# A change to a kernel

A Trainium2 kernel in raw Bass. Each change is traced through the code before it is run; then its result is given, and at the end why.

## The inputs

From the reference program:

~~~python
D_MODEL = 1024
BATCH = 1
SEQ = 1024
DEPTH = 1
DEC_BATCH = 8
DEC_SEQ = 4
PAST_LEN = 2048
PAGE_SIZE = 128
CONV_CH = 512
CONV_W = 31
N_HEADS = 8
HEAD_DIM = 64
N_KV = 2
Q_PER_KV = N_HEADS // N_KV
ROPE_DIM = HEAD_DIM // 4
ROPE_THETA = 500000.0
CMP_BLOCK = 64
SEL_BLOCK = CMP_BLOCK
N_SEL = 16
WINDOW = 512
WIN_BLOCK = 128
CMP_HID = 2 * HEAD_DIM
D_MIX = CONV_CH + N_HEADS * HEAD_DIM
COL_Q = N_HEADS * HEAD_DIM
COL_KV = 2 * N_KV * HEAD_DIM
COL_GATE = 3 * N_HEADS
D_IN = 2 * CONV_CH + COL_Q + 3 * COL_KV + COL_GATE
N_GROUPS = 4
EXPERTS_PER_GROUP = 8
N_EXPERTS = N_GROUPS * EXPERTS_PER_GROUP
TOP_K = 2
D_EXPERT = 512
MOE_CHUNK = 128
RMS_EPS = 1e-6
LN_EPS = 1e-5
NEG_INF = -1e30
ATT_SCALE = HEAD_DIM ** -0.5
kernel_name = 'hymba_conformer_nsa_hmoe_step'
~~~

The reference program's inputs, by name, type and shape:

~~~text
x_prompt: float32 [1, 1024, 1024]
x_sample: float32 [8, 4, 1024]
cache_cmp_kv: float32 [1, 160, 128, 2, 2, 64]
cache_sel_kv: float32 [1, 160, 128, 2, 2, 64]
state_win_kv: float32 [1, 8, 512, 2, 2, 64]
state_conv: float32 [1, 8, 30, 512]
page_table: int32 [8, 16]
ln1: float32 [1, 1024]
w_in: float32 [1, 1024, 2328]
conv_dw_w: float32 [1, 31, 512]
conv_dw_b: float32 [1, 512]
conv_ln_g: float32 [1, 512]
conv_ln_b: float32 [1, 512]
cmp_pos_emb: float32 [1, 64, 2, 64]
w_cmp_k1: float32 [1, 64, 64, 128]
w_cmp_k2: float32 [1, 128, 64]
w_cmp_v1: float32 [1, 64, 64, 128]
w_cmp_v2: float32 [1, 128, 64]
out_norm_conv: float32 [1, 512]
out_norm_att: float32 [1, 512]
w_out: float32 [1, 1024, 1024]
ln2: float32 [1, 1024]
w_router_group: float32 [1, 1024, 4]
w_router_expert: float32 [1, 1024, 32]
w_exp_gate: float32 [1, 32, 1024, 512]
w_exp_up: float32 [1, 32, 1024, 512]
w_exp_down: float32 [1, 32, 512, 1024]
ln_final: float32 [1024]
~~~

## The kernel

This version passes the check below. Parts that the changes do not touch are left out, as marked.

~~~python
from contextlib import ExitStack
import concourse.bass as bass
import numpy as np
from concourse import mybir
ALU = mybir.AluOpType
ACT = mybir.ActivationFunctionType
AX = mybir.AxisListType
F32 = mybir.dt.float32
I32 = mybir.dt.int32
U32 = mybir.dt.uint32
P = 128
D = 1024
SEQ = 1024
NB, NS = 8, 4
PAST = 2048
PAGE = 128
CH, TAPS = 512, 31
# ... lines 18 to 20 left out
KT_ = D // P
TILES = 9
NQ = 8
TOKENS = SEQ + NB * NS
# ... lines 25 to 30 left out
PAGES = PAST // PAGE
HALF = 4 * PAGES
EXPERTS, GROUPS, DE = 32, 4, 512
ROUNDS = EXPERTS
COLS = 2 * ROUNDS
# ... lines 36 to 92 left out
        self.eng, self.sem, self.count = eng, sem, count
# ... lines 94 to 97 left out
def build(nc, a):
    _, const_at, const_small = const_table()
    with ExitStack() as ctx:
        arena = ctx.enter_context(nc.sbuf_tensor("arena", [P, 52884], F32))
        ints = ctx.enter_context(nc.sbuf_tensor("ints", [P, 4 * ROUNDS + 5], I32))
        page_row = ctx.enter_context(nc.sbuf_tensor("page_row", [1, NB * PAGES], I32))[:]
        row_ints = page_row
        ps = ctx.enter_context(nc.psum_tensor("ps", [P, 8, 512], F32))
        scratch_h = nc.dram_tensor("scratch_h", [TOKENS, D], F32, kind="Internal").ap()
# ... lines 107 to 109 left out
        def sem(name):
            if name not in semaphores:
                semaphores[name] = nc.alloc_semaphore(name)
            return semaphores[name]
# ... lines 114 to 122 left out
        def flat(off, n):
            return arena[:, off:off + n]
# ... lines 125 to 129 left out
        A3 = take(4656)
# ... lines 131 to 133 left out
        def con(name, n=P):
            o, w = const_at[name]
            return CON[:n, o:o + w]
        ident = con("ident")
# ... lines 138 to 184 left out
        left = [[(c, j) for j in range(TAPS)] for c in range(2)]
# ... lines 186 to 195 left out
        def load_pages(eng, cache, places, into, event, part=slice(0, 256)):
# ... lines 197 to 200 left out
        with nc.Block() as block:
            @block.sync
            def _(sp):
# ... lines 204 to 209 left out
                for t in range(TILES):
                    sp.dma_start(x_all[:rows(t), t, :], x_rows[t]).then_inc(sem(f"x_in{t}"), 16)
                    if t == 1:
                        sp.dma_start(CON, a["consts"][:, 0:const_small]).then_inc(sem("const_in"), 16)
                        sp.dma_start(gain[:, 0:D], a["ln1"].partition_broadcast(P)).then_inc(sem("ln1_in"), 16)
# ... lines 215 to 321 left out
            def _(act):
                chain = Chain(act, sem("act_chain"), count["act"])
                def moments(t):
# ... lines 325 to 330 left out
                    act.activation(sd[:n, t:t + 1], ms[:n, t:t + 1], ACT.Sqrt,
                                   bias=con("eps")[:n, 0:1]).then_inc(sem("sd_ready"), 1)
# ... lines 333 to 419 left out
            def _(dve):
                chain = Chain(dve, sem("dve_chain"), count["dve"])
                def normed(t):
# ... lines 423 to 427 left out
                    dve.scalar_tensor_tensor(xn[:n, t % 2, :], x_all[:n, t, :], rstd[:n, t:t + 1],
                                             gain[:n, 0:D], ALU.mult, ALU.mult).then_inc(sem("xn_ready"), 1)
# ... lines 430 to 472 left out
                def sample_taps(c):
# ... lines 474 to 478 left out
                    dve.sem_inc(sem("sample_tapped"), 1)
# ... lines 480 to 566 left out
        def cmp_pages(eng, q, odd):
            if q < 2:
                places = first_places[q, odd]
            else:
                places = page_places(eng, a["cache_cmp"], (2 * q + odd) * PAGES)
# ... lines 572 to 579 left out
        with nc.Block() as block:
# ... lines 581 to 648 left out
            def _(act):
# ... lines 650 to 655 left out
                act.activation(csd, mv[:, :, 1], ACT.Sqrt, bias=con("eps")[:, 1:2]).then_inc(sem("conv_sd"), 1)
# ... lines 657 to 667 left out
                act.activation(csd, css, ACT.Sqrt, bias=con("eps")[:, 0:1]).then_inc(sem("conv_sd"), 1)
# ... lines 669 to 793 left out
        with nc.Block() as block:
# ... lines 795 to 800 left out
            def _(pe):
# ... lines 802 to 808 left out
                def turn_blocks(i):
# ... lines 810 to 812 left out
                    pe.transpose(ps[:, 2, 0:P], cmp_s[:, i % 3, :], ident).then_inc(sem("cmp_p_turned"), 1)
# ... lines 814 to 861 left out
                def turn(h):
                    m = keys(h // 2)
                    pe.wait_ge(sem("exp_done"), h + 1)
                    for c in range(first_chunk[h], first_chunk[h + 1]):
                        _, o, n = chunk_list[c]
                        bank_free("chunk", c)
                        for j in range(n):
                            mm = pe.transpose(ps[:, turn_bank("chunk", c), j * P:(j + 1) * P],
                                              probs_of(h, m)[:, (o + j) * P:(o + j + 1) * P], ident)
                        mm.then_inc(sem("turned"), 1)
                def values(p):
                    i, w, r = pairs[p]
                    first, m = span(i, w)
                    last = first_chunk[2 * p + 2] - 1
                    pe.wait_ge(sem("pT_act"), copied_by("act", last))
                    pe.wait_ge(sem("pT_dve"), copied_by("dve", last))
                    if r == 0 and p > 0:
                        pe.wait_ge(sem("out_copied"), p // R)
                    for j in range(m):
                        for g in range(KV):
                            mm = pe.matmul(ps[64 * g:64 * g + 64, 6, r * P:(r + 1) * P],
                                           vals[:, first + j, w, 64 * g:64 * g + 64],
                                           pT[:, (2 * p + g) % 3, j * P:(j + 1) * P],
                                           start=(j == 0), stop=(j == m - 1), tile_position=(0, 64 * g))
                    mm.then_inc(sem("valued"), 1)
                def turn_back(tile, w):
# ... lines 888 to 890 left out
                    for r in range(R):
                        mm = pe.transpose(ps[:, turn_bank("back", b), r * P:(r + 1) * P], outT[:, r * P:(r + 1) * P], ident)
# ... lines 893 to 919 left out
            def _(pool):
                for b in range(2):
                    places = page_places(pool, a["cache_sel"], HALF + b * PAGES)
                    if b == 1:
                        pool.wait_ge(sem("block_v_ready"), 1)
                    load_pages(pool, a["cache_sel"], places, lambda q: early_keys(b, q), f"sel_keys{b}", slice(0, P))
# ... lines 926 to 973 left out
            def _(dve):
                chain = Chain(dve, sem("dve_chain"), count["dve"])
                chain(dve.tensor_scalar(cmp_add, con("cmp_ok"), -NEG, NEG, ALU.mult, ALU.add))
# ... lines 977 to 981 left out
                for i in range(NQ + 1):
                    if i < NQ:
# ... lines 984 to 988 left out
                        add = cmp_add[:, PBLK * i:PBLK * i + PBLK].unsqueeze(1).unsqueeze(1)\
                            .to_broadcast([P, KV, R, PBLK])
# ... lines 991 to 994 left out
                        dve.tensor_tensor(s, s, st[:, 0:8].unsqueeze(2).to_broadcast([P, 8, PBLK]),
                                          ALU.subtract).then_inc(sem("cmp_scored_dve"), 1)
                    if i >= 1:
# ... lines 998 to 1004 left out
                        if P * k < CMP - 1:
                            ok = con("cmp_ok")[:, PBLK * k:PBLK * k + PBLK].unsqueeze(1).to_broadcast([P, 8, PBLK])
                            ins = dve.tensor_tensor(s, s, ok, ALU.mult)
                        chain(ins)
                        dve.tensor_tensor(s, s, st[:, 8:16].unsqueeze(2).to_broadcast([P, 8, PBLK]), ALU.mult)\
                           .then_inc(sem("cmp_probs"), 1)
                def maximum(p):
# ... lines 1012 to 1014 left out
                    for g in range(KV):
                        h = 2 * p + g
                        s = scores(p, g)
                        if w == WIN and i >= 4:
                            dve.tensor_tensor(s[:, 0:P], s[:, 0:P], con("low"), ALU.add)
                        chain(dve.tensor_tensor(s[:, (m - 1) * P:m * P], s[:, (m - 1) * P:m * P], con("causal"),
# ... lines 1021 to 1023 left out
                def combine(i, w):
# ... lines 1025 to 1028 left out
                    chain(dve.tensor_tensor(weighted.rearrange("p (g r d) -> p r g d", g=KV, r=R),
                                            ps[:, turn_bank("back", 2 * i + w), :]
                                            .rearrange("p (r g d) -> p r g d", r=R, g=KV),
                                            st[:, 8:16].rearrange("p (g r) -> p r g", g=KV).unsqueeze(3)
                                            .to_broadcast([P, R, KV, HD]), ALU.mult))
# ... lines 1034 to 1052 left out
        s_sel = [flat(A3 + 2080 * half, PAST + 32) for half in range(2)]
# ... lines 1054 to 1056 left out
        r5 = [A3 + 4160]
# ... lines 1058 to 1068 left out
        att_g = gain[:, D:D + 512]
# ... lines 1070 to 1073 left out
        OUT_BANK = (4, 5)
# ... lines 1075 to 1086 left out
        with nc.Block() as block:
            @block.sync
            def _(sp):
# ... lines 1090 to 1095 left out
                places = page_places(sp, a["cache_sel"], HALF + 2 * PAGES)
                sp.wait_ge(sem("s_scored"), 4)
                load_pages(sp, a["cache_sel"], places, lambda q: pages[:, 2 * PAGES + q, 0:P], "sel_keys2", slice(0, P))
                places = page_places(sp, a["cache_sel"], HALF)
# ... lines 1100 to 1102 left out
                load_pages(sp, a["cache_sel"], places, lambda q: pages[:, q, 0:P], "sel_values0", slice(P, 2 * P))
                places = page_places(sp, a["cache_sel"], HALF + 3 * PAGES)
# ... lines 1105 to 1107 left out
                load_pages(sp, a["cache_sel"], places, lambda q: pages[:, 3 * PAGES + q, P:2 * P], "sel_values3",
                           slice(P, 2 * P))
            @block.gpsimd
            def _(pool):
                places = page_places(pool, a["cache_sel"], HALF + 3 * PAGES)
                pool.wait_ge(sem("s_scored"), 4)
                load_pages(pool, a["cache_sel"], places, lambda q: pages[:, 3 * PAGES + q, 0:P], "sel_keys3", slice(0, P))
                places = page_places(pool, a["cache_sel"], HALF + 2 * PAGES)
                load_pages(pool, a["cache_sel"], places, lambda q: spare_values[:, P * q:P * q + P], "sel_values2",
                           slice(P, 2 * P))
                places = page_places(pool, a["cache_sel"], HALF + PAGES)
                load_pages(pool, a["cache_sel"], places, lambda q: pages[:, PAGES + q, 0:P], "sel_values1",
                           slice(P, 2 * P))
            @block.tensor
            def _(pe):
                def by_batch(half, bank, at, n, right, last=True):
                    for b in range(4):
                        mm = pe.matmul(ps[32 * b:32 * b + 32, bank, at:at + n], q_diag[:, 4 * half + b, :], right(b),
                                       start=True, stop=True, tile_position=(0, 32 * b))
                    return mm
                def small_scores():
# ... lines 1129 to 1133 left out
                    for half in range(2):
                        mm = pe.matmul(ps[:, ROW_BANK, 24 * half:24 * half + 24],
                                       con("pick_token", NB * NS)[:, P * half:P * half + P],
# ... lines 1137 to 1151 left out
                def importance():
                    pe.wait_ge(sem("s_cmp_normed"), 1)
                    for part in range(2):
                        for half in range(2):
                            o = 64 * part + 32 * half
                            mm = pe.matmul(ps[o:o + 32, RANK_BANK, 0:SBLK], con("of_query"), s_cmp[:, half, :],
                                           start=True, stop=True, tile_position=(0, o))
                    mm.then_inc(sem("importance"), 1)
                def spread_flags():
                    pe.wait_ge(sem("ranked"), 1)
                    pe.matmul(ps[:, RANK_BANK, 64:128], con("to_query"), flags, start=True, stop=True)\
                      .then_inc(sem("flags_spread"), 1)
                def turn(half, n):
                    if n < 4:
                        pe.wait_ge(sem("s_exp"), 3 * half + n // 2 + 1)
                        for j in range(4):
                            mm = pe.transpose(ps[:, turned_to[n], j * P:(j + 1) * P],
                                              s_sel[half][:, (4 * n + j) * P:(4 * n + j + 1) * P], ident)
                    elif n == 4:
                        pe.wait_ge(sem("s_exp"), 3 * half + 3)
                        for j in range(4):
                            mm = pe.transpose(ps[:, turned_to[n], j * P:(j + 1) * P], s_win[half][:, j * P:(j + 1) * P],
                                              ident)
                    else:
                        if half:
                            pe.wait_ge(sem("sample_out_copied"), 1)
                        pe.transpose(ps[:32, turned_to[n], 0:P], s_sel[half][:, PAST:PAST + 32], ident)
                        pe.transpose(ps[:32, turned_to[n], P:2 * P], s_win[half][:, 512:544], ident)
                        mm = pe.transpose(ps[:32, turned_to[n], 2 * P:3 * P], s_cmp[:, half, :], ident)
# ... lines 1181 to 1184 left out
                def values(half, at, terms):
                    for k, (left, right) in enumerate(terms):
                        for b in range(4):
                            o = slice(32 * b, 32 * b + 32)
                            mm = pe.matmul(ps[o, OUT_BANK[half], at:at + P], left[:, o], right(b), start=(k == 0),
                                           stop=(k == len(terms) - 1), tile_position=(0, 32 * b))
# ... lines 1191 to 1205 left out
                def turn_rows(half):
                    pe.wait_ge(sem("combined_rows"), half + 1)
                    pe.transpose(ps[:, ROW_BANK, 0:P], sample_rows, ident).then_inc(sem("sampled_turned"), 1)
# ... lines 1209 to 1229 left out
                for r in range(R):
                    mm = pe.transpose(ps[:32, ROW_BANK, r * P:(r + 1) * P], att_sT[:, r, :], ident)
                mm.then_inc(sem("sample_turned"), 1)
            def copy_turned_half(eng, copy, name, half):
                for n in range(6):
                    if turned_copier[n] == name:
                        eng.wait_ge(sem("s_turned"), 6 * half + n + 1)
                        bank = ps[:, turned_to[n], :].rearrange("p (s n) -> p s n", n=P)
                        if n == 5:
                            ins = copy(spT[:32, OWN_SEL:OWN_SEL + 3, :], bank[:32, 0:3])
                        else:
                            ins = copy(spT[:, 4 * n:4 * n + 4, :], bank)
                        ins.then_inc(sem(f"sT_{name}"), 1)
            @block.scalar
            def _(act):
# ... lines 1245 to 1254 left out
                act.activation(att_sd[:, 0:NQ], att_ss[:, 0:NQ], ACT.Sqrt, bias=con("eps")[:, 0:1])\
                   .then_inc(sem("att_sd"), 1)
                act.activation(forced, con("eps")[:, 0:1], ACT.Exp)
# ... lines 1258 to 1271 left out
            def _(dve):
# ... lines 1273 to 1279 left out
                own_head = con("own_head").unsqueeze(1).to_broadcast([P, 3, 8])
# ... lines 1281 to 1287 left out
                dve.tensor_tensor(s_cmp, s_cmp, cmp_sum.unsqueeze(2).to_broadcast([P, 2, SBLK]), ALU.mult)\
                   .then_inc(sem("s_cmp_normed"), 1)
                dve.wait_ge(sem("importance"), 1)
                for part in range(2):
                    o = slice(64 * part, 64 * part + 64)
                    dve.tensor_copy(itself[o], ps[o, RANK_BANK, 16 * part:16 * part + 16])
                chain(dve.tensor_copy(imp, ps[:, RANK_BANK, 0:SBLK]))
                other = imp.unsqueeze(1).to_broadcast([P, 16, SBLK])
                this = itself.unsqueeze(2).to_broadcast([P, 16, SBLK])
                dve.tensor_tensor(above, other, this, ALU.is_gt)
                chain(dve.tensor_tensor(equal, other, this, ALU.is_equal))
# ... lines 1299 to 1302 left out
                for part in range(2):
                    for half in range(2):
                        o = slice(64 * part + 32 * half, 64 * part + 32 * half + 32)
                        ins = dve.tensor_scalar(flags[o, 32 * half + 16 * part:32 * half + 16 * part + 16], rank[o],
# ... lines 1307 to 1312 left out
                def mask_scores(half):
                    own = con("own")[:, 32 * half:32 * half + 32]
                    at = OWN_AT + 64 * half
                    for c in range(4):
                        dve.wait_ge(sem("s_scored"), 4 * half + c + 1)
                        chosen = mask[:, half, 8 * c:8 * c + 8].unsqueeze(2).to_broadcast([P, 8, CMP])
# ... lines 1319 to 1327 left out
                    chain(dve.tensor_tensor(s_win[half][:, 0:512], ps[:, WIN_BANK, :], con("win"), ALU.add))
# ... lines 1329 to 1338 left out
                def combine_rows(half):
                    bank, w = ps[:, OUT_BANK[half], :], weight5[:, half]
                    dve.wait_ge(sem("sampled"), half + 1)
                    chain(dve.tensor_scalar(sample_rows, bank[:, 0:P], w[:, 0:1], None, ALU.mult))
                    for n in (1, 2):
                        ins = dve.scalar_tensor_tensor(sample_rows, bank[:, n * P:n * P + P], w[:, n:n + 1], sample_rows,
# ... lines 1345 to 1374 left out
        x_res = flat(AQ, TILES * D).rearrange("p (t n) -> p t n", n=D)
        ln2_g, final_g = gain[:, 0:D], gain[:, D + 512:2 * D + 512]
# ... lines 1377 to 1382 left out
        junk6 = flat(A3, D)
        logits = flat(A3 + 1024, TILES * 36).rearrange("p (t n) -> p t n", n=36)
        st6 = flat(A3 + 1352, 72).rearrange("p (q n) -> p q n", q=8)
        with nc.Block() as block:
            @block.sync
            def _(sp):
# ... lines 1389 to 1395 left out
                def store(t):
                    sp.wait_ge(sem("h_ready"), t + 1)
                    sp.dma_start(scratch_h[P * t:P * t + rows(t), :],
# ... lines 1399 to 1410 left out
            def _(pe):
                def turn_mix(t):
# ... lines 1413 to 1415 left out
                    for half, src in enumerate((conv, att)):
                        sv = src[:n, t, :].rearrange("p (m c) -> p c m", c=4)
                        for c in range(4):
                            mm = pe.transpose(ps[:, half, c * P:c * P + n], sv[:, c, :], ident[:n, :n])
# ... lines 1420 to 1429 left out
                def mix_last():
                    n = rows(NQ)
                    pe.wait_ge(sem("merged0"), NQ)
                    for k in range(KT_):
                        for q in range(4):
                            mm = pe.matmul(ps[n * q:n * q + n, 2, 0:256], mixT[:, NQ % 2, k, 0:n],
                                           w_out[:, k, 256 * q:256 * q + 256], start=(k == 0), stop=(k == KT_ - 1),
                                           tile_position=(0, n * q))
                    mm.then_inc(sem("last_mixed"), 1)
                def turn_h(t):
# ... lines 1440 to 1442 left out
                    for k in range(KT_):
                        mm = pe.transpose(ps[:, 4 + k // 4, (k % 4) * P:(k % 4) * P + n], hv[:, k, :], ident[:n, :n])
# ... lines 1445 to 1477 left out
            def _(act):
# ... lines 1479 to 1483 left out
                act.activation(att_sd[:n, NQ:TILES], att_ss[:n, NQ:TILES], ACT.Sqrt, bias=con("eps")[:n, 0:1])\
# ... lines 1485 to 1495 left out
                for t in range(1, TILES + 1):
                    q, n = t - 1, rows(t - 1)
                    if q == NQ:
                        act.wait_ge(sem("last_mixed"), 1)
                        for part in range(2):
                            ins = act.activation(x_res[:n, q, 256 * part:256 * part + 256],
                                                 ps[n * part:n * part + n, 2, 0:256], ACT.Copy)
# ... lines 1503 to 1507 left out
                    act.activation(st6[:n, 4, q:q + 1], st6[:n, 3, q:q + 1], ACT.Sqrt,
                                   bias=con("eps")[:n, 0:1]).then_inc(sem("x_sd"), 1)
# ... lines 1510 to 1518 left out
            def _(dve):
# ... lines 1520 to 1542 left out
                def merge_last():
                    n = rows(NQ)
                    dve.wait_ge(sem("last_mixed"), 1)
                    for part in range(2, 4):
                        ins = dve.tensor_copy(x_res[:n, NQ, 256 * part:256 * part + 256],
                                              ps[n * part:n * part + n, 2, 0:256])
# ... lines 1549 to 1591 left out
        r7 = [A3]
# ... lines 1593 to 1597 left out
        token_of = [ints[:, 0:ROUNDS + 1], ints[:, ROUNDS:2 * ROUNDS + 1]]
        row_of = [ints[:, 2 * ROUNDS + 1:3 * ROUNDS + 1], ints[:, 3 * ROUNDS + 1:4 * ROUNDS + 1]]
        wide7 = A4
        one_slot = flat(A3 + 2048, 2 * TILES * P).rearrange("p (q n) -> p q n", n=P)
        by_chunk = flat(A1 + 16384, 4 * TILES * COLS).rearrange("p (q n) -> p q n", n=2 * COLS)
        one_token, one_chunk = by_chunk[:, :, 0:COLS], by_chunk[:, :, COLS:2 * COLS]
# ... lines 1604 to 1612 left out
        ends_le = flat(wide7 + 2912, ROUNDS * E_).rearrange("p (c e) -> p c e", e=E_)
        lane = flat(wide7 + 3936, P)
        rows_f = flat(wide7 + 4064, ROUNDS)
        empty = flat(wide7 + 4236, COLS)
        group4 = tmp7(36, 4)
        cand4 = tmp7(36, 4)
        exp4 = tmp7(36, 4)
        g_max, c_max, p_top, m1, m2, diff, inv_d, sum4 = (tmp7(TILES) for _ in range(8))
        n_large, n_small, cum, large_at, small_at, spill, shift, ones64 = (tmp7(n) for n in (32, 32, 64, 32, 32, 32, 32, 64))
        n_both = tmp7(64)
        valid7 = tmp7(TILES)
        rounds_f, half_n, excess, on_large = tmp7(1), tmp7(1), tmp7(1), tmp7(ROUNDS)
        keys_f = tmp7(ROUNDS)
        expert_f = tmp7(2 * ROUNDS + 1)
        expert_o = flat(wide7 + 4096, ROUNDS)
        destf, dest_q, dest_c = (flat(wide7 + 4128 + 2 * TILES * q, 2 * TILES) for q in range(3))
# ... lines 1629 to 1647 stand in the diff
            return eng.value_load(row_ints[0:1, 2 * ROUNDS:2 * ROUNDS + 1], min_val=1, max_val=ROUNDS)
        def expert_weights(sp):
            n_rounds = round_count(sp)
            with sp.Fori(0, ROUNDS) as i:
                with sp.If(i < n_rounds):
                    places = [sp.value_load(row_ints[0:1, bass.ds(i + s * ROUNDS, 1)], min_val=0, max_val=EXPERTS - 1)
                              for s in range(2)]
# ... lines 1655 to 1661 stand in the diff
                        sp.dma_start(w_down[s],
# ... lines 1663 to 1679 stand in the diff
                pool.wait_ge(sem(f"out_ids_ready{s}"), i + 1)
            for s in range(2):
                pool.dma_start(scratch_first[s:s + 1, :], CON[0:1, 0:16]).then_inc(sem(f"y_out{s}"), 16)
            n_rounds = round_count(pool)
            pool.wait_ge(sem("table_ready"), 1)
            for s in range(2):
                take_ids(s, 0, 0)
                gather(s)
            pool.wait_ge(sem("rows_ready"), 1)
            with pool.Fori(0, ROUNDS) as i:
                with pool.If(i < n_rounds):
# ... lines 1691 to 1698 left out
                    with pool.If(i < n_rounds):
                        take_rows(LARGE, out_l, i)
                        pool.wait_ge(sem("y_l_act"), i + 2)
                        pool.wait_ge(sem("y_l_dve"), i + 2)
                    with pool.If(i < n_rounds):
                        pool.indirect_dma_start(scratch_y, bass.IndirectOffsetOnAxis(ap=out_l.bitcast(U32), axis=0),
                                                y_l, None, bounds_check=2 * TOKENS, oob_is_err=False)\
                            .then_inc(sem("y_out0"), 16)
                        take_rows(SMALL, out_s, i)
                        pool.wait_ge(sem("y_s_dve"), i + 2)
                        pool.wait_ge(sem("y_out0"), i * 16 + 32)
                    with pool.If(i < n_rounds):
                        pool.indirect_dma_start(scratch_y2, bass.IndirectOffsetOnAxis(ap=out_s.bitcast(U32), axis=0),
                                                y_s, None, bounds_check=4 * TOKENS + 1, oob_is_err=False)\
                            .then_inc(sem("y_out1"), 16)
            for s in range(2):
                pool.wait_ge(sem(f"y_out{s}"), n_rounds * 16 + 16)
                pool.wait_ge(sem(f"xg_in{s}"), n_rounds * 16 + 16)
        def expert_products(pe):
            def turn_large(n):
                pe.wait_ge(sem("xg_in0"), n * 16 + 16)
                v = xg_l.rearrange("p (m k) -> p k m", k=KT_)
                for k in range(KT_):
# ... lines 1722 to 1730 stand in the diff
                    mm = pe.matmul(ps[:, bank, :], xgT_l[:, k, :], w[LARGE][:, k, :],
                                   start=(k == 0), stop=(k == KT_ - 1))
# ... lines 1733 to 1740 stand in the diff
            n_rounds = round_count(pe)
            pe.wait_ge(sem("table_ready"), 1)
            turn_large(0)
            pe.wait_ge(sem("xg_in1"), 16)
            turn_small()
            with pe.Fori(0, ROUNDS) as i:
                with pe.If(i < n_rounds):
                    pe.wait_ge(sem("xgT_l_act"), i + 1)
                    pe.wait_ge(sem("xgT_l_dve"), i + 1)
                    pe.wait_ge(sem("y_l_act"), i + 1)
# ... lines 1751 to 1755 left out
                    pe.wait_ge(sem("xgT_s"), i + 1)
# ... lines 1757 to 1763 left out
                    for q in range(4):
                        mm = pe.transpose(ps[:, 6, q * P:(q + 1) * P], v[:, q // 2, q % 2, :], ident)
# ... lines 1766 to 1769 left out
                    for k in range(2):
                        mm = pe.transpose(ps[:, 7, k * P:(k + 1) * P], v[:, k, :], ident)
# ... lines 1772 to 1775 left out
                    for half in range(2):
                        for q in range(4):
                            mm = pe.matmul(ps[:, half, :], hidT_l[:, q // 2, q % 2, :],
                                           w_down[LARGE][:, q // 2, q % 2, 512 * half:512 * half + 512],
# ... lines 1780 to 1784 left out
                    for q in range(4):
                        for half in range(2):
                            mm = pe.matmul(ps[HF * half:HF * half + HF, 2, :],
                                           hidT_s[:, q % 2, HF * (q // 2):HF * (q // 2) + HF],
                                           w_down[SMALL][:, q // 2, q % 2, 512 * half:512 * half + 512],
                                           start=(q == 0), stop=(q == 3), tile_position=(0, HF * half))
                    mm.then_inc(sem("downed1"), 1)
        def expert_silu(act):
# ... lines 1793 to 1796 left out
            def copy_small(n):
                act.wait_ge(sem("xg_turned1"), n + 2)
                act.activation(xgT_s.rearrange("p k n -> p (k n)"), ps[:, 3, :], ACT.Copy).then_inc(sem("xgT_s"), 1)
            act.sem_inc(sem("y_l_act"), 1)
# ... lines 1801 to 1803 left out
            with act.Fori(0, ROUNDS) as i:
                with act.If(i < n_rounds):
# ... lines 1806 to 1808 left out
                    act.activation(hid_s, ps[:, 2, 0:HH], ACT.Silu).then_inc(sem("silu_s"), 1)
# ... lines 1810 to 1819 left out
        def expert_copies(dve):
# ... lines 1821 to 1824 left out
            for name in ("y_l_dve", "y_s_dve"):
                dve.sem_inc(sem(name), 1)
            n_rounds = round_count(dve)
            copy_large(0)
            with dve.Fori(0, ROUNDS) as i:
                with dve.If(i < n_rounds):
# ... lines 1831 to 1835 left out
                    dve.tensor_tensor(hid_s, hid_s, ps[:, 3, 0:HH], ALU.mult).then_inc(sem("hid_s"), 1)
# ... lines 1837 to 1839 left out
                    dve.tensor_copy(hidT_s.rearrange("p k n -> p (k n)"), ps[:, 7, 0:HH]).then_inc(sem("hidT_s"), 1)
# ... lines 1841 to 1846 left out
        with nc.Block() as block:
            @block.sync
            def _(sp):
                o, w = const_at["lane"]
                sp.dma_start(lane, a["consts"][:, o:o + w]).then_inc(sem("lane_in"), 16)
                expert_weights(sp)
            @block.tensor
            def _(pe):
                for name in ("upped0", "upped1", "downed0", "downed1", "xg_turned0", "xg_turned1"):
                    pe.sem_inc(sem(name), 1)
                pe.wait_ge(sem("counted"), 1)
                fb = both.rearrange("p t n -> p (t n)")
                pe.matmul(ps[:, 0, 0:288], con("before"), fb, start=True, stop=True)
                pe.matmul(ps[:, 1, 0:288], con("ones"), fb, start=True, stop=True).then_inc(sem("prefixed"), 1)
# ... lines 1861 to 1868 stand in the diff
            def _(act):
                act.wait_ge(sem("group_shifted"), 1)
# ... lines 1871 to 1878 stand in the diff
                chain = Chain(dve, sem("dve_chain"), count["dve"])
                def wide(v, n):
                    return v.unsqueeze(2).to_broadcast([P, TILES, n])
                def each(v):
                    return v.unsqueeze(1).to_broadcast([P, TILES, E_])
                def first_max(out, vals_, top, order, n):
                    c = cand4 if n == G_ else cand
                    chain(dve.tensor_reduce(top, vals_, AX.X, ALU.max))
                    chain(dve.tensor_tensor(c, vals_, wide(top, n), ALU.is_equal))
                    chain(dve.tensor_tensor(c, c, con(order).unsqueeze(1).to_broadcast([P, TILES, n]), ALU.mult))
                    chain(dve.tensor_reduce(c_max, c, AX.X, ALU.max))
                    chain(dve.tensor_tensor(out, c, wide(c_max, n), ALU.is_equal))
# ... lines 1891 to 1894 left out
                for t in range(TILES):
                    ins = dve.tensor_tensor(le_m[:, t].rearrange("p (g e) -> p g e", g=G_),
                                            le[:, t].rearrange("p (g e) -> p g e", g=G_),
                                            cand4[:, t].unsqueeze(2).to_broadcast([P, G_, E_ // G_]), ALU.add)
# ... lines 1899 to 1904 left out
                chain(dve.tensor_scalar(valid7, con("token"), float(TOKENS), None, ALU.is_lt))
# ... lines 1906 to 1920 left out
                steps = con("steps").rearrange("p (h k) -> p h k", h=2)
                for h in range(2):
                    ins = dve.tensor_tensor(steps7[:, h], base[:, TILES, :].unsqueeze(2).to_broadcast([P, E_, 9]),
                                            steps[:, h].unsqueeze(1).to_broadcast([P, E_, 9]), ALU.is_gt)
# ... lines 1925 to 1933 left out
                chain(dve.tensor_scalar(on_large, con("chunk")[:, 0:ROUNDS], half_n, None, ALU.is_lt))
# ... lines 1935 to 1937 left out
                ids0 = con("chunk", 1)[:, 0:ROUNDS]
                ends, keys0 = ends_le[0:1], keys_f[0:1].unsqueeze(2).to_broadcast([1, ROUNDS, E_])
                def first_expert(out, key, last):
                    chain(dve.tensor_scalar(keys_f[0:1], ids0, key, None, ALU.add))
                    chain(dve.tensor_tensor(ends, last.unsqueeze(1).to_broadcast([1, ROUNDS, E_]), keys0, ALU.is_le))
                    chain(dve.tensor_reduce(out, ends, AX.X, ALU.add))
                first_expert(expert_f[0:1, 0:ROUNDS], con("chunk", 1)[:, 0:1], cum[0:1, 0:E_])
                first_expert(expert_f[0:1, ROUNDS:2 * ROUNDS], all_large[0:1], cum[0:1, E_:2 * E_])
# ... lines 1946 to 1949 left out
                chain(dve.tensor_tensor(expert_f[0:1, 0:ROUNDS], expert_f[0:1, 0:ROUNDS], expert_o[0:1], ALU.add))
                chain(dve.tensor_scalar(expert_f[0:1, 0:2 * ROUNDS], expert_f[0:1, 0:2 * ROUNDS], float(E_ - 1), None,
                                        ALU.min))
                chain(dve.tensor_copy(expert_f[0:1, 2 * ROUNDS:2 * ROUNDS + 1], rounds_f[0:1]))
                dve.tensor_copy(row_ints[0:1, 0:2 * ROUNDS + 1], expert_f[0:1, 0:2 * ROUNDS + 1])\
# ... lines 1955 to 1959 left out
                chain(dve.tensor_scalar(excess, excess, float(ROUNDS), None, ALU.add))
# ... lines 1961 to 1964 left out
                chain(dve.tensor_scalar(shift, shift, float(ROUNDS), float(P), ALU.add, ALU.mult))
# ... lines 1966 to 1978 left out
                chunks7 = con("chunk").unsqueeze(1).to_broadcast([P, 2 * TILES, COLS])
                def every(v, n):
                    return v.unsqueeze(2).to_broadcast([P, 2 * TILES, n])
                chain(dve.tensor_tensor(one_chunk, chunks7, every(dest_q, COLS), ALU.is_le))
                chain(dve.tensor_reduce(dest_c, one_chunk, AX.X, ALU.add))
                chain(dve.tensor_scalar(dest_c, dest_c, -1.0, None, ALU.add))
                chain(dve.tensor_tensor(one_chunk, chunks7, every(dest_c, COLS), ALU.is_equal))
                for j in range(2):
                    o = slice(j * TILES, (j + 1) * TILES)
                    chain(dve.tensor_tensor(one_token[:, o], one_chunk[:, o],
                                            con("token").unsqueeze(2).to_broadcast([P, TILES, COLS]), ALU.mult))
                    dve.scalar_tensor_tensor(one_chunk[:, o], one_chunk[:, o], float(1 + j * TOKENS),
                                             one_token[:, o], ALU.mult, ALU.add)
                chain(dve.scalar_tensor_tensor(dest_q, dest_c, -float(P), destf, ALU.mult, ALU.add))
                dve.wait_ge(sem("lane_in"), 16)
                dve.tensor_tensor(one_slot, lane.unsqueeze(1).to_broadcast([P, 2 * TILES, P]),
                                  every(dest_q, P), ALU.is_equal).then_inc(sem("one_hots"), 1)
                dve.memset(ints[:, 2 * ROUNDS:2 * ROUNDS + 1], 0)
# ... lines 1997 to 2014 stand in the diff
            def _(pool):
                expert_rows(pool)
        YS = 3
        y_rows = flat(A1, YS * 2048).rearrange("p (s j n) -> p s j n", s=YS, j=2)
        final = flat(A1 + YS * 2048, 2048).rearrange("p (s n) -> p s n", s=2)
        junk9 = flat(A1 + YS * 2048 + 2048, D)
        st9 = flat(A1 + YS * 2048 + 3072, 48).rearrange("p (q n) -> p q n", n=16)
        sd9, rs9, ms9 = st9[:, 0, :], st9[:, 1, :], st9[:, 2, :]
        with nc.Block() as block:
            @block.sync
            def _(sp):
                for t in range(TILES):
# ... lines 2027 to 2029 left out
                    for j in range(2):
                        o = 1 + j * TOKENS + P * t
# ... lines 2032 to 2063 left out
            def _(act):
                chain = Chain(act, sem("act_chain"), count["act"])
                for t in range(TILES):
# ... lines 2067 to 2070 left out
                    act.activation(sd9[:n, t:t + 1], ms9[:n, t:t + 1], ACT.Sqrt, bias=con("eps")[:n, 0:1])\
                       .then_inc(sem("sd9_ready"), 1)
OUT_SHAPES = {
    "out0": (SEQ, D), "out1": (NB * NS, D),
# ... lines 2075 to 2077 left out
def kernel(**inputs):
# ... lines 2079 to 2095 left out
    q = w[:, D:D + 512].reshape(D, KV, R, HD).transpose(0, 2, 1, 3).reshape(D, 512)
    kv = w[:, D + 512:D + 1280].reshape(D, 3, KV, 2, HD).transpose(0, 1, 3, 2, 4).reshape(D, 768)
    d["w_in"] = np.concatenate([w[:, :D], q, kv, w[:, D + 1280:]], axis=1)
# ... lines 2099 to 2126 left out
    shapes = [(1, SEQ, D), (NB, NS, D), (1, 1, SEQ, KV, 2, HD), (1, NB, NS, KV, 2, HD),
# ... lines 2128 to 2136 left out
~~~

## The check

Each version is built for the chip and then run in the instruction-level simulator with its race detector on. The run must end, and the outputs must be finite and agree with the reference within bounds. A version can fail by a data race, a semaphore race, a deadlock, NaN or inf, wrong values, a read of memory that it has not written, or a refusal by the build. The simulator fills memory that was never written with NaN and refuses most reads of bytes that still belong to an earlier tile.

## Change 1, to the kernel above

~~~diff
--- before.py
+++ after.py
@@ -1629,19 +1629,21 @@
         LARGE, SMALL = 0, 1
         w_gate = [flat(A2 + 12288 * s, 4096).rearrange("p (k n) -> p k n", k=KT_) for s in range(2)]
         w_up = [flat(A2 + 12288 * s + 4096, 4096).rearrange("p (k n) -> p k n", k=KT_) for s in range(2)]
+        w_rows = ("a (p k) n -> (a p) k n", "a (h p k) n -> (a p) h k n")
         w_down = [flat(A2 + 12288 * s + 8192, 4096).rearrange("p (h k n) -> p h k n", h=2, k=2) for s in range(2)]
         HF = P // 2
-        xg_l, xg_s = flat(A3, D), flat(A3 + 1024, D)[0:HF]
+        xg_l, xg_s = flat(A3, D), flat(A3 + 1024, D // 2)
         xgT_l = flat(A3 + 2048, D).rearrange("p (k n) -> p k n", k=KT_)
-        xgT_s = flat(A3 + 3072, D // 2).rearrange("p (k n) -> p k n", k=KT_)
+        xgT_s = flat(A3 + 3072, D // 2).rearrange("p (k n) -> p k n", k=KT_ // 2)
         hid_l, hid_s = flat(A4, DE), flat(A4 + 512, DE // 2)
         hidT_l = flat(A4 + 768, DE).rearrange("p (h k n) -> p h k n", h=2, k=2)
         hidT_s = flat(A4 + 1280, DE // 2).rearrange("p (k n) -> p k n", k=2)
         y_l, y_s = flat(A4 + 1536, D), flat(A4 + 2560, D // 2)
         ID = 4 * ROUNDS + 1
-        ids_l, ids_s = ints[:, ID:ID + 1], ints[0:HF, ID + 1:ID + 2]
+        ids_l, ids_s = ints[:, ID:ID + 1], ints[:, ID + 1:ID + 2]
         out_l, out_s = ints[:, ID + 2:ID + 3], ints[:, ID + 3:ID + 4]
         scratch_y2 = scratch_y.rearrange("r (h n) -> (r h) n", h=2)
+        scratch_h2 = scratch_h.rearrange("r (h n) -> (r h) n", h=2)
         HH = DE // 2
         def round_count(eng):
             eng.wait_ge(sem("plan_ready"), 1)
@@ -1655,7 +1657,10 @@
                     for s, e in enumerate(places):
                         sp.wait_ge(sem(f"upped{s}"), i + 1)
                         for w, name in ((w_gate, "w_gate"), (w_up, "w_up")):
-                            sp.dma_start(w[s], a[name][bass.ds(e, 1)].rearrange("a (p k) n -> (a p) k n", k=KT_))\
+                            rows_of = a[name][bass.ds(e, 1)].rearrange(w_rows[s], k=KT_) if s == LARGE else \
+                                a[name][bass.ds(e, 1)].rearrange(w_rows[s], h=2, k=KT_ // 2)
+                            into = w[s] if s == LARGE else w[s].rearrange("p (h k) n -> p h k n", h=2)
+                            sp.dma_start(into, rows_of)\
                               .then_inc(sem(f"{name}_in{s}"), 16)
                     for s, e in enumerate(places):
                         sp.wait_ge(sem(f"downed{s}"), i + 1)
@@ -1663,17 +1668,17 @@
                                      a["w_down"][bass.ds(e, 1)].rearrange("a (h p k) n -> (a p) h k n", h=2, k=2))\
                           .then_inc(sem(f"w_down_in{s}"), 16)
         def expert_rows(pool):
-            places = ((xg_l, ids_l), (xg_s, ids_s))
+            places = ((xg_l, ids_l, scratch_h, TOKENS - 1), (xg_s, ids_s, scratch_h2, 2 * TOKENS - 1))
             def take_ids(s, c, n):
                 ids = places[s][1]
                 pool.tensor_copy(ids, token_of[s][0:ids.shape[0], bass.ds(c, 1)]).then_inc(sem(f"ids_ready{s}"), 1)
                 pool.wait_ge(sem(f"xg_turned{s}"), n + 1)
                 pool.wait_ge(sem(f"ids_ready{s}"), n + 1)
             def gather(s):
-                into, ids = places[s]
-                pool.indirect_dma_start(into, None, scratch_h,
+                into, ids, table, last = places[s]
+                pool.indirect_dma_start(into, None, table,
                                         bass.IndirectOffsetOnAxis(ap=ids.bitcast(U32), axis=0),
-                                        bounds_check=TOKENS - 1, oob_is_err=False)\
+                                        bounds_check=last, oob_is_err=False)\
                     .then_inc(sem(f"xg_in{s}"), 16)
             def take_rows(s, ids, i):
                 pool.tensor_copy(ids, row_of[s][:, bass.ds(i, 1)]).then_inc(sem(f"out_ids_ready{s}"), 1)
@@ -1722,9 +1727,9 @@
                     mm = pe.transpose(ps[:, 4 + k // 4, (k % 4) * P:(k % 4 + 1) * P], v[:, k, :], ident)
                 mm.then_inc(sem("xg_turned0"), 1)
             def turn_small():
-                v = xg_s.rearrange("p (m k) -> p k m", k=KT_)
-                for k in range(KT_):
-                    mm = pe.transpose(ps[:, 3, k * HF:(k + 1) * HF], v[:, k, :], ident[:HF, :HF])
+                v = xg_s.rearrange("p (m k) -> p k m", k=KT_ // 2)
+                for k in range(KT_ // 2):
+                    mm = pe.transpose(ps[:, 3, k * P:(k + 1) * P], v[:, k, :], ident)
                 mm.then_inc(sem("xg_turned1"), 1)
             def project_large(w, bank):
                 for k in range(KT_):
@@ -1733,8 +1738,9 @@
                 return mm
             def project_small(w, bank):
                 for k in range(KT_):
+                    part, q = k // (KT_ // 2), k % (KT_ // 2)
                     for h in range(2):
-                        mm = pe.matmul(ps[HF * h:HF * h + HF, bank, 0:HH], xgT_s[:, k, :],
+                        mm = pe.matmul(ps[HF * h:HF * h + HF, bank, 0:HH], xgT_s[:, q, HF * part:HF * part + HF],
                                        w[SMALL][:, k, HH * h:HH * h + HH], start=(k == 0), stop=(k == KT_ - 1),
                                        tile_position=(0, HF * h))
                 return mm
@@ -1861,8 +1867,11 @@
                 pe.wait_ge(sem("one_hots"), 1)
                 for q in range(2 * TILES):
                     n = rows(q % TILES)
-                    mm = pe.matmul(ps[:, 2, 0:2 * COLS], one_slot[:n, q, :], by_chunk[:n, q, :],
-                                   start=(q == 0), stop=(q == 2 * TILES - 1))
+                    of_chunk = by_chunk[:n, q, :].rearrange("p (a s c) -> p s a c", a=2, s=2)
+                    both_halves = one_slot[:n, q, 0:HF].unsqueeze(1).to_broadcast([n, 2, HF])
+                    for s, left in ((LARGE, one_slot[:n, q, :]), (SMALL, both_halves)):
+                        mm = pe.matmul(ps[:, 2 + s, 0:COLS], left, of_chunk[:, s],
+                                       start=(q == 0), stop=(q == 2 * TILES - 1))
                 mm.then_inc(sem("table_made"), 1)
                 expert_products(pe)
             @block.scalar
@@ -1871,8 +1880,6 @@
                 act.activation(exp4, exp4, ACT.Exp).then_inc(sem("group_exp"), 1)
                 act.wait_ge(sem("diff_ready"), 1)
                 act.activation(diff, diff, ACT.Exp).then_inc(sem("diff_exp"), 1)
-                act.wait_ge(sem("small_rows"), 1)
-                act.dma_start(rows_f[HF:P, :], rows_f[0:HF, :]).then_inc(sem("rows_doubled"), 16)
                 expert_silu(act)
             @block.vector
             def _(dve):
@@ -1997,18 +2004,20 @@
                 dve.memset(xg_l, 0.0)
                 chain(dve.memset(xg_s, 0.0))
                 dve.wait_ge(sem("table_made"), 1)
-                chain(dve.tensor_scalar(empty, ps[:, 2, COLS:2 * COLS], 0.0, 8.0 * TOKENS, ALU.is_equal, ALU.mult))
+                empty2 = empty.rearrange("p (s c) -> p s c", s=2)
+                chain(dve.tensor_scalar(empty2, ps[:, 2:4, ROUNDS:COLS], 0.0, 8.0 * TOKENS, ALU.is_equal, ALU.mult))
                 chain(dve.memset(empty[0:1, :], 0.0))
-                dve.tensor_tensor(ints[:, 0:2 * ROUNDS], empty, ps[:, 2, 0:COLS], ALU.add).then_inc(sem("table_ready"), 1)
-                chain(dve.tensor_tensor(rows_f[0:HF], empty[0:HF, ROUNDS:COLS], ps[0:HF, 2, COLS + ROUNDS:2 * COLS],
-                                        ALU.add))
-                dve.tensor_scalar(rows_f[0:HF], rows_f[0:HF], 2.0, None, ALU.mult).then_inc(sem("small_rows"), 1)
-                dve.tensor_tensor(row_of[LARGE], empty[:, 0:ROUNDS], ps[:, 2, COLS:COLS + ROUNDS], ALU.add)\
+                chain(dve.tensor_tensor(rows_f, empty2[:, SMALL], ps[:, 3, 0:ROUNDS], ALU.add))
+                dve.tensor_tensor(ints[:, 0:ROUNDS], empty2[:, LARGE], ps[:, 2, 0:ROUNDS], ALU.add)
+                chain(dve.tensor_scalar(ints[:, ROUNDS:2 * ROUNDS], rows_f, 2.0, con("upper"), ALU.mult, ALU.add))
+                dve.sem_inc(sem("table_ready"), 1)
+                chain(dve.tensor_tensor(rows_f, empty2[:, SMALL], ps[:, 3, ROUNDS:COLS], ALU.add))
+                dve.tensor_tensor(row_of[LARGE], empty2[:, LARGE], ps[:, 2, ROUNDS:COLS], ALU.add)\
                    .then_inc(sem("large_rows"), 1)
                 dve.wait_ge(sem("large_rows"), 1)
                 dve.wait_ge(sem("table_ready"), 1)
-                dve.wait_ge(sem("rows_doubled"), 16)
-                dve.tensor_scalar(row_of[SMALL], rows_f, con("upper"), None, ALU.add).then_inc(sem("rows_ready"), 1)
+                dve.tensor_scalar(row_of[SMALL], rows_f, 2.0, con("upper"), ALU.mult, ALU.add)\
+                   .then_inc(sem("rows_ready"), 1)
                 dve.wait_ge(sem("rows_ready"), 1)
                 expert_copies(dve)
             @block.gpsimd
~~~

### Trace

1. The hunks in order.
   - `w_rows` is new. `xg_s` goes from [64, 1024] to [128, 512], `xgT_s` is viewed as 4 x 128 instead of 8 x 64, `ids_s` covers 128 partitions, and `scratch_h2` views `scratch_h` as half rows.
   - `expert_weights`: small gate and up loads use another row order.
   - `expert_rows`: the table and bound depend on `s`.
   - `turn_small`: four full transposes into bank 3.
   - `project_small`: the stationary operand is sliced by `part`, `q`.
   - Table matmuls: LARGE to bank 2, SMALL to bank 3, 64 columns each, with a repeated stationary operand for SMALL.
   - Scalar engine: the wait on `small_rows` and the `rows_doubled` DMA go.
   - Vector engine: `empty2`, small ids, `table_ready` and both row tables are recomputed from banks 2 and 3.

2. Do the small weights still meet the right activations? For SMALL, `"a (h p k) n -> (a p) h k n"` with h=2, k=4 puts row 512h+4p+k on partition p at index 4h+k. `xg_s` viewed as `"p (m k) -> p k m"` gives column 4m+k of a half row. After the transpose, `xgT_s[m, q, 64*part + t]` holds h[t, 512*part+4m+q]. In `project_small`, k=0 gives part 0, q 0 (row 4p); k=5 gives part 1, q 1 (row 512+4p+1); k=7 gives row 512+4p+3. Each matches its weight row, and the contraction is over 128 partitions. The arithmetic agrees.

3. Sizes. `flat(A3 + 1024, 512)` ends at A3+1536, within the old 1024 columns. `xgT_s` stays 512 wide, and `turn_small` fills 4*128 = 512 fp32, exactly bank 3, which `copy_small` reads as `ps[:, 3, :]`. `ids_s` is column ID+1 = 130 of the 133 in `ints`; `out_s` is column 132. All fit.

4. The ids. A filled small slot has token t; the id is 2t + `upper`. Assuming `upper` is 0 for partitions 0-63 and 1 for 64-127 (its table is left out, but the old `row_of[SMALL]` used it exactly so), this names the two half rows. The bound is 2*1056-1 = 2111. An empty slot gives 2*8448 = 16896 or 16897, beyond the bound and skipped with `oob_is_err=False`. Partition 0 is zeroed by the memset of `empty[0:1]`, so its id is 0. Partition 64 is no longer zeroed when slot 0 is empty, so its gather and scatter are skipped. Its counterpart wrote only the second half of dummy row 0, while the final reads start at `o = 1 + ...`. `xg_s` was memset to zero on all its partitions, so no unwritten bytes reach the transpose.

5. The table matmul. `by_chunk` is 128 wide: token columns 0:64, chunk columns 64:128, each split 32 large and 32 small. `"p (a s c) -> p s a c"` with a=2, s=2 makes `of_chunk[:, s]` [n, 2, 32], 64 elements: tokens then chunks. The output is `ps[:, 2 + s, 0:64]`. The repeated left operand is [n, 2, 64] with step 0 over an outer free dimension, 128 columns; partitions still come from dim 0. The two groups interleave but lie in different banks, so one `start` does not clear the other's bits. Slots 0-63 appear on partitions 0-63 and again on 64-127, which replaces the removed DMA. Whether the builder takes 3-D free shapes here is not printed; no printed line forbids them.

6. Removed waits. `small_rows` and `rows_doubled` are each dropped with both their increments and their waits. No waiter is orphaned.

7. `rows_f` is written under `chain`, read into `ints[:, ROUNDS:2 * ROUNDS]` under `chain`, then rewritten; each has the required completion wait. The LARGE ids write directly precedes the chained small one on the Vector queue, which the Trainium skill calls strict FIFO. The standalone `sem_inc(sem("table_ready"), 1)` follows that chained completion, so the ids are covered.

8. Who touches bank 3 after `table_ready`? The Vector order is now: `dve.sem_inc(sem("table_ready"), 1)`, then `chain(dve.tensor_tensor(rows_f, empty2[:, SMALL], ps[:, 3, ROUNDS:COLS], ALU.add))`. That reads bank 3, columns 32-63, on all partitions, after the signal. Before the change the reads after `table_ready` were of bank 2 only.

9. The Tensor side: `pe.wait_ge(sem("table_ready"), 1)`, `turn_large(0)`, `pe.wait_ge(sem("xg_in1"), 16)`, `turn_small()`. The last writes `ps[:, 3, 0:128]` first, overwriting columns 32-63. Is something between them ordered after the Vector read? `turn_large(0)` waits on `xg_in0` at 16 and writes banks 4 and 5. `xg_in0` and `xg_in1` come from the pool's two `gather` calls.

10. The pool side: `pool.wait_ge(sem("table_ready"), 1)`, then for s=0 and s=1 `take_ids(s, 0, 0)` and `gather(s)`, and only afterwards `pool.wait_ge(sem("rows_ready"), 1)`. Inside `take_ids`, the wait on `xg_turned{s}` at 1 is met by the Tensor engine's initial `sem_inc`, and `ids_ready{s}` at 1 by the pool's own copy. Thus `xg_in1` can reach 16 with only `table_ready` behind it, so this path gives no order after the bank 3 read.

11. Could a later Vector signal close it? The Vector `copy_large(0)` follows `rows_ready`, and the Tensor loop waits `xgT_l_dve` at 1, but that wait lies inside the Fori, after `turn_small()`. It protects bank 2 against `project_small`, hence the row reads in bank 2 are ordered. It comes too late for bank 3. Scalar's bank 3 copy waits `xg_turned1` at 2 and says nothing about Vector.

12. The interval contains gathers of roughly microseconds, so the read would usually finish first in time and values would likely be right. Yet nothing enforces it: a write and a read of the same bytes of bank 3 on two engines, which the Trainium skill says must be semaphore-guarded by bank and quadrant.

13. Weighing: layouts, bounds and the doubled table close; the shape of the matmul operands is a small build risk. The missing order between `ps[:, 3, ROUNDS:COLS]` read by Vector and `turn_small` written by Tensor exists on every schedule, so the race detector is expected to report it first.

Verdict before the run: it fails with a data race (chance of passing: 12 in 100).

### Result

The version was refused by the build.

~~~text
AssertionError: matmul: the stationary operand (lhsT) lowers to [[52884, 128], [0, 2], [1, 64]], which must be a [K, M] pattern with exactly one free dimension (got 3 dims including the partition dim); slice or rearrange lhsT so its free dims merge (the compiler back end: "RHS AP can only have one free dimension")
  line 2134, in kernel: build(nc, args)
  line 1859, in build: @block.tensor
  line 1873, in _: mm = pe.matmul(ps[:, 2 + s, 0:COLS], left, of_chunk[:, s],
~~~

## Trying a fix

The build refuses a matmul whose stationary operand lowers to [[52884, 128], [0, 2], [1, 64]]. That is `both_halves`: 128 partitions, then `unsqueeze(1).to_broadcast([n, 2, HF])` puts a step of 0 before 64 slots. The two dims cannot merge, and lhsT may have one free dimension. The LARGE matmul of the same loop, with the same kind of moving operand, was accepted. The repair can put slots 0 to 63 on both partition halves of bank 3 with a plain [n, 64] operand. Two column tiles do so, as in `project_small`; a doubled `one_slot` would need more space. Steps 8 to 11 also hold: Vector reads `ps[:, 3, ROUNDS:COLS]` after `table_ready`, unordered against `turn_small`. The signal can be moved behind that read.

~~~diff
--- before.py
+++ after.py
@@ -1869,8 +1869,7 @@
                     n = rows(q % TILES)
                     of_chunk = by_chunk[:n, q, :].rearrange("p (a s c) -> p s a c", a=2, s=2)
-                    both_halves = one_slot[:n, q, 0:HF].unsqueeze(1).to_broadcast([n, 2, HF])
-                    for s, left in ((LARGE, one_slot[:n, q, :]), (SMALL, both_halves)):
-                        mm = pe.matmul(ps[:, 2 + s, 0:COLS], left, of_chunk[:, s],
-                                       start=(q == 0), stop=(q == 2 * TILES - 1))
+                    for s, o, m in ((LARGE, 0, P), (SMALL, 0, HF), (SMALL, HF, HF)):
+                        mm = pe.matmul(ps[o:o + m, 2 + s, 0:COLS], one_slot[:n, q, 0:m], of_chunk[:, s],
+                                       start=(q == 0), stop=(q == 2 * TILES - 1), tile_position=(0, o))
                 mm.then_inc(sem("table_made"), 1)
                 expert_products(pe)
@@ -2011,6 +2010,6 @@
                 dve.tensor_tensor(ints[:, 0:ROUNDS], empty2[:, LARGE], ps[:, 2, 0:ROUNDS], ALU.add)
                 chain(dve.tensor_scalar(ints[:, ROUNDS:2 * ROUNDS], rows_f, 2.0, con("upper"), ALU.mult, ALU.add))
+                chain(dve.tensor_tensor(rows_f, empty2[:, SMALL], ps[:, 3, ROUNDS:COLS], ALU.add))
                 dve.sem_inc(sem("table_ready"), 1)
-                chain(dve.tensor_tensor(rows_f, empty2[:, SMALL], ps[:, 3, ROUNDS:COLS], ALU.add))
                 dve.tensor_tensor(row_of[LARGE], empty2[:, LARGE], ps[:, 2, ROUNDS:COLS], ALU.add)\
                    .then_inc(sem("large_rows"), 1)
~~~

Every stationary operand now has one free dimension. The SMALL outputs cover partitions 0 to 63 and 64 to 127 of bank 3, in separate quadrants, so neither `start` clears the other's bits. `table_ready` now follows the last Vector read of bank 3, before any transpose there. The last token tile has 32 rows and a 64-column tile at column 64, a shape that is likely but not certainly accepted. The half-row gathers, not yet built, are the other risk; the arithmetic closes, so a pass is favoured. Chance of passing: 80 in 100.

The patched version passed the check.

The run confirms the two column tiles, the 32-row last token tile among them, and the half-row gathers; it was in the simulator, not on a chip. The patch cures the refused operand. Moving `sem_inc(sem("table_ready"), 1)` behind the bank 3 read closes the order that the trace found missing, but no run tested that hunk alone. It gives up the overlap of that read with the first gathers.

## Why change 1 failed

The rule that decides the case is the message's own: a stationary operand has exactly one free dimension. Two free dimensions, each with a count above 1, merge into one only if the outer step equals the inner count times the inner step, here 64. The moving operand `of_chunk[:, s]` also has two free dimensions, and the patched version still passes one there, so the refusal concerns the stationary side alone.

Before the change the table matmul took `one_slot[:n, q, :]` whole, and a DMA doubled the small rows afterwards.

The second fault, read from the code and not shown by a run, falls under the Trainium skill's PSUM rule: guard by bank and quadrant with a semaphore. Before the change the reads after `table_ready` were of bank 2, not of the bank that `turn_small()` fills.

On a chip. The build refuses this version, so no program exists and nothing reaches a chip.

The trace in hindsight. Step 5 went wrong. It described the operand exactly, "[n, 2, 64] with step 0 over an outer free dimension", then let it pass with "no printed line forbids them". A merge test of step 0 against 64 shows that it is not a plain [K, M] operand. Other printed stationary operands, such as `xgT_l[:, k, :]` and `hidT_s[:, q % 2, HF * (q // 2):HF * (q // 2) + HF]`, each have one free dimension, so a repeated left operand called for that test.

Step 13 also ranked wrongly: it called this "a small build risk" and put the race first, though a refused build leaves nothing for the race detector to run.

The race of steps 8 to 11 follows from the printed waits, but no run showed it, since the build stopped first. That `chain` waits for the completion of the instruction it is given is taken from its use, since the body of `Chain` is left out; the order in the patched version rests on it.

To carry over. When a change feeds a matmul a broadcast or rearranged stationary operand, write out its step and count pairs and test that the free dimensions merge into one. Settle that before ranking a race, because the build is met first.
